# A change to a kernel

A Trainium2 kernel in raw Bass. Each change is traced through the code before it is run; then its result is given, and at the end why.

## The inputs

From the reference program:

~~~python
D_MODEL = 2048
BATCH = 1
SEQ = 256
DEPTH = 2
N_HEADS = 16
HEAD_DIM = D_MODEL // N_HEADS
BRANCH = N_HEADS * HEAD_DIM
PLE_DIM = 256
ROPE_THETA = 10000.0
SB_Q_BLOCK = 128
MOBA_BLOCK = 256
MOBA_TOPK = 3
MOBA_Q_CHUNK = 64
N_A = DEPTH // 2
N_B = DEPTH - N_A
DEEPNORM_ALPHA = (2.0 * DEPTH) ** 0.25
DEEPNORM_BETA = (8.0 * DEPTH) ** -0.25
LN_EPS = 1e-5
NEG_BIG = -1e30
kernel_name = 'yoco_stickbreak_moba_hybrid'
_drawn_inputs = setup_inputs
def setup_inputs(seed: int = 0) -> dict:
    key = jax.random.key(seed)
    ks = jax.random.split(key, 13)
    f32 = jnp.float32
    def nrm(k, shape, scale):
        return jax.random.normal(k, shape, f32) * scale
    return {
        'x': nrm(ks[0], (BATCH, SEQ, D_MODEL), 1.0),
        'p': nrm(ks[1], (DEPTH, BATCH, SEQ, PLE_DIM), 1.0),
        'w_in_a': nrm(ks[2], (N_A, D_MODEL, 4 * BRANCH), D_MODEL ** -0.5),
        'w_out_a': nrm(ks[3], (N_A, BRANCH, D_MODEL), BRANCH ** -0.5 * DEEPNORM_BETA),
        'w_kv': nrm(ks[4], (D_MODEL, 2 * BRANCH), D_MODEL ** -0.5),
        'ln_kv_g': 1.0 + nrm(ks[5], (D_MODEL,), 0.02),
        'ln_kv_b': nrm(ks[6], (D_MODEL,), 0.02),
        'w_in_b': nrm(ks[7], (N_B, D_MODEL, 2 * BRANCH), D_MODEL ** -0.5),
        'w_out_b': nrm(ks[8], (N_B, BRANCH, D_MODEL), BRANCH ** -0.5 * DEEPNORM_BETA),
        'ln_g': 1.0 + nrm(ks[9], (DEPTH, D_MODEL), 0.02),
        'ln_b': nrm(ks[10], (DEPTH, D_MODEL), 0.02),
        'w_ple': nrm(ks[11], (DEPTH, PLE_DIM, D_MODEL), PLE_DIM ** -0.5),
        'w_ple_gate': nrm(ks[12], (DEPTH, D_MODEL, D_MODEL), D_MODEL ** -0.5),
    }
def setup_inputs(seed=0):
    import zlib
    import numpy as np
    out = dict(_drawn_inputs(seed))
    spreads = {}
    factors = {'ln_kv_g': 8.0, 'ln_kv_b': 8.0}
    for name, (base, spread) in spreads.items():
        noise = np.random.default_rng([zlib.crc32(name.encode()), seed]).standard_normal(out[name].shape)
        drawn = base * np.exp(spread * noise) if base else spread * noise
        out[name] = jnp.asarray(drawn.astype(out[name].dtype))
    for name, factor in factors.items():
        out[name] = (out[name] * factor).astype(out[name].dtype)
    return out
~~~

## The kernel

This version passes the check below. Parts that the changes do not touch are left out, as marked.

~~~python
import math
from contextlib import ExitStack
import concourse.bass as bass
import numpy as np
from concourse import mybir
F32 = mybir.dt.float32
F32R = mybir.dt.float32r
BF16 = mybir.dt.bfloat16
ALU = mybir.AluOpType
ACT = mybir.ActivationFunctionType
AX = mybir.AxisListType
P = 128
NEG = -1e30
LN_EPS = 1e-5
COLS = 512
# ... lines 16 to 19 left out
def build(nc, xt, x, pt, w_in_a, w_out_a, w_kv, w_in_b, w_out_b, w_ple, w_ple_gate,
          ln_rows, ln_cols, rope, out):
    D, T = xt.shape
    TT = T // P
    KT = D // P
    DH = P
    HG = COLS // DH
    G = D // COLS
# ... lines 28 to 33 left out
    assert TT == 2 and PC == SPLITS and LAYERS == 2 and HG == 4 and G == 4
# ... lines 35 to 62 left out
    with ExitStack() as ctx:
        def sb(name, shape, dt=F32):
            return ctx.enter_context(nc.sbuf_tensor(name, [P, *shape], dt))
        def sem(name):
            return ctx.enter_context(nc.semaphore(name))
# ... lines 68 to 70 left out
        act0 = sb("act0", [2, KT, T], F32R)
# ... lines 72 to 75 left out
        q_parts = nc.alloc_sbuf_tensor_at("q_parts", [P, 2, HG, T], F32R, offset=big1_at)
        k_parts = nc.alloc_sbuf_tensor_at("k_parts", [P, 2, HG, P], F32R, offset=big1_at + 4 * 2 * HG * T)
        sp_parts = nc.alloc_sbuf_tensor_at("sp_parts", [P, 2, 2, 2, SC], F32R, offset=big1_at)
        w_parts = nc.alloc_sbuf_tensor_at("w_parts", [P, 2, 2, 2, T], F32R, offset=big1_at)
        heads = sb("heads", [3 * HG * T + 2 * 2 * SC])
# ... lines 81 to 84 left out
        stage = sb("stage", [HG * T])
        q1_parts = nc.alloc_sbuf_tensor_at("q1_parts", [P, 2, HG, P], F32R, offset=stage_at)
# ... lines 87 to 94 left out
        ln_col = sb("ln_col", [3, 2, KT])
# ... lines 96 to 104 left out
        aux = ctx.enter_context(nc.psum_tensor("aux", [P, 4 * COLS], F32))
        x2_spill = nc.dram_tensor("x2_spill", [T, D], F32).ap()
        tokens = "p (t n) -> p t n"
        qn, kn, vn_a, zn_a = (big0[:, i * TT * COLS:(i + 1) * TT * COLS].rearrange(tokens, t=TT)
                              for i in range(4))
        q_all = big0[:, :].rearrange("p (h t) -> p h t", t=T)
        sz_all = big1[:, :].rearrange("p (h t) -> p h t", t=T)
        x_raw = big1[:, :].rearrange("p (k t) -> p k t", t=T)
        res = [big1[:, :].rearrange(tokens, t=TT), big0[:, :].rearrange(tokens, t=TT)]
        ple = [big0[:, :].rearrange(tokens, t=TT), big1[:, :].rearrange(tokens, t=TT)]
        HT = HG * T
        kT = heads[:, 0:HT].rearrange("p (h t) -> p h t", t=T)
        qT = heads[:, HT:2 * HT].rearrange("p (h t) -> p h t", t=T)
        prob = heads[:, 2 * HT:2 * HT + 4 * SC].rearrange("p (b h c) -> p b h c", b=2, c=SC)
        gt = heads[:, 2 * HT + 4 * SC:].rearrange("p (h t) -> p h t", t=T)
        gain = heads[:, 0:D]
        offset = heads[:, D:2 * D]
        rope_tmp = heads[:, 0:HT].rearrange("p (t h d) -> p t h d", t=TT, d=DH)
        roped_out = heads[:, 2 * HT:3 * HT].rearrange("p (t h d) -> p t h d", t=TT, d=DH)
        roped_rows = heads[:, 2 * HT:3 * HT].rearrange(tokens, t=TT)
        stage_kt = stage[:, :].rearrange("p (k t) -> p k t", t=T)
        stage_tn = stage[:, :].rearrange(tokens, t=TT)
        p_raw = stage[:, 0:PIECE_K * T].rearrange("p (k t) -> p k t", t=T)
        neg_upper_raw, neg_ones_raw = stage[:, 0:P], stage[:, P:2 * P]
        k1_parts = act1[:, :, KT - HG:KT, :]
        w1_parts = k1_parts.rearrange("p s (b h) t -> p s b h t", b=2)
        p_act = act0[:, :, KT - PIECE_K:KT, :]
        aux_b = aux[:, :].rearrange("p (b n) -> p b n", n=COLS)
        aux_kt = [aux[:, 0:HT].rearrange("p (k t) -> p k t", t=T),
                  aux[:, HT:2 * HT].rearrange("p (k t) -> p k t", t=T)]
        def acc_of(parity):
            if isinstance(parity, int):
                return acc[:, parity * 2 * COLS:(parity + 1) * 2 * COLS].rearrange(tokens, t=TT)
            return acc[:, bass.ts(parity, 2 * COLS)].rearrange(tokens, t=TT)
        def quarter(ap, c):
            return ap[:, HG * c:HG * c + HG] if isinstance(c, int) else ap[:, bass.ds(c * HG, HG)]
        def columns(ap, c):
            return ap[:, :, COLS * c:COLS * c + COLS] if isinstance(c, int) else ap[:, :, bass.ts(c, COLS)]
        def scores_of(b):
            return aux_b[:, 2 * b:2 * b + 2, 0:SC]
        w_landed = [sem(f"dma_w_landed{i}") for i in range(RAWS)]
        x_landed = [sem(f"dma_x_landed{i}") for i in range(PC)]
        tables_landed = sem("dma_tables_landed")
        res_landed = [sem(f"dma_res_landed{i}") for i in range(G)]
        p_landed = sem("dma_p_landed")
        ln_rows_landed = sem("dma_ln_rows_landed")
        x2_spilled = sem("dma_x2_spilled")
        out_stored = sem("dma_out_stored")
        consts_done = sem("pool_consts_done")
        rstd_done = sem("pool_rstd_done")
        gained = sem("pool_gained")
        x1_ready = sem("pool_x1_ready")
        q_group_ready = sem("pool_q_group_ready")
# ... lines 158 to 163 stand in the diff
        abs_done = sem("act_abs_done")
        exp_done = sem("act_exp_done")
        ln_done = sem("act_ln_done")
        probs_raw = sem("act_probs_raw")
        w_ready = sem("act_w_ready")
        sp_hi = sem("act_sp_hi")
        q_hi = sem("act_q_hi")
        k_hi = sem("act_k_hi")
        v_hi = sem("act_v_hi")
        weights_hi = sem("act_weights_hi")
        sz_ready = sem("act_sz_ready")
        ple_evac = sem("act_ple_evac")
        sig_ready = sem("act_sig_ready")
        normed_1 = sem("act_normed_1")
        lo_ready = sem("dve_lo_ready")
        act_ready = sem("dve_operand_ready")
        p_ready = sem("dve_p_ready")
        chunk_evac = sem("dve_chunk_evac")
        tile_0_added = sem("dve_tile_0_added")
        masked = sem("dve_masked")
        sp_raw = sem("dve_sp_raw")
        sp_ready = sem("dve_sp_ready")
        sp_lo = sem("dve_sp_lo")
        q_lo = sem("dve_q_lo")
        k_lo = sem("dve_k_lo")
        v_lo = sem("dve_v_lo")
        weights_lo = sem("dve_weights_lo")
        gated = sem("dve_gated")
        rope_mul = sem("dve_rope_mul")
        roped = sem("dve_roped")
        neg_max_ready = sem("dve_neg_max_ready")
        inv_ready = sem("dve_inv_ready")
        probs_ready = sem("dve_probs_ready")
        stats_done = sem("dve_stats_done")
        moments_done = sem("dve_moments_done")
        var_done = sem("dve_var_done")
# ... lines 200 to 205 stand in the diff
        tile_0_done = sem("pe_tile_0_done")
        qT_psum = sem("pe_qT_psum")
        kT_psum = sem("pe_kT_psum")
        scores_ready = sem("pe_scores_ready")
        cum_ready = sem("pe_cum_ready")
        probsT_psum = sem("pe_probsT_psum")
        pv_done = sem("pe_pv_done")
        zT_psum = sem("pe_zT_psum")
        lnT_psum = sem("pe_lnT_psum")
        x2T_psum = sem("pe_x2T_psum")
        block = ctx.enter_context(nc.Block())
        @block.sync
        def _(sp):
            def load(n, r, matrix, j, c):
                rows = matrix[j * PIECE_K * P:(j + 1) * PIECE_K * P, :]
                cols = rows[:, c * COLS:(c + 1) * COLS] if isinstance(c, int) else rows[:, bass.ts(c, COLS)]
                if not isinstance(n, int) or n >= RAWS:
                    sp.wait_ge(lo_ready, n - RAWS + 1)
                sp.dma_start(raw[:, r % RAWS], cols.rearrange("(k p) n -> p k n", p=P)) \
                    .then_inc(w_landed[r % RAWS], 16)
            def load_chunk(n, base, matrix, c):
                for j in range(PC):
                    load(n + j, (base + j) % SPLITS, matrix, j, c)
            wa = w_in_a[0]
            for j in range(PC):
                sp.dma_start(x_raw[:, PIECE_K * j:PIECE_K * (j + 1), :],
                             xt[j * PIECE_K * P:(j + 1) * PIECE_K * P, :].rearrange("(k p) t -> p k t", p=P)) \
                    .then_inc(x_landed[j], 16)
                load(j, j, wa, j, 0)
            load_chunk(PC, 0, wa, G)
            with sp.Fori(0, G - 1) as g:
                n = g * (4 * PC) + 2 * PC
                load_chunk(n, 0, wa, g + 2 * G)
                load_chunk(n + PC, 0, wa, g + 3 * G)
                load_chunk(n + 2 * PC, 0, wa, g + 1)
                load_chunk(n + 3 * PC, 0, wa, g + 1 + G)
            load_chunk(N_OUT[0] - 2 * PC, 0, wa, 3 * G - 1)
            load_chunk(N_OUT[0] - PC, 0, wa, 4 * G - 1)
            def load_out_ple_gate(layer, w_out):
                n = N_OUT[layer]
                for i, (c, j) in enumerate(OUT_ORDER):
                    load(n + i, (n + i) % SPLITS, w_out, j, c)
                for c in range(G):
                    load(N_PLE[layer] + c, (N_PLE[layer] + c) % SPLITS, w_ple[layer], 0, c)
                with sp.Fori(0, G) as c:
                    load_chunk(c * PC + N_GATE[layer], N_GATE[layer], w_ple_gate[layer], c)
            load_out_ple_gate(0, w_out_a[0])
            with sp.Fori(0, 2 * G) as c:
                load_chunk(c * PC + N_Q, N_Q, w_in_b[0], c)
            with sp.Fori(0, G) as g:
# ... lines 256 to 269 left out
        def _(pool):
# ... lines 271 to 297 left out
            def gain_and_offset(layer):
                pool.wait_ge(ln_rows_landed, 32 * (layer + 1))
                for c in range(G):
                    x1 = columns(res[layer], c)
                    row = lambda r: r[:, c * COLS:(c + 1) * COLS].unsqueeze(1).broadcast_to((P, TT, COLS))
                    pool.wait_ge(lnT_psum, (2 * G if layer else 0) + c + 1)
# ... lines 304 to 311 left out
            pool.dma_start(ln_col[:, :, :, :], ln_cols).then_inc(tables_landed, 16)
# ... lines 313 to 338 left out
        def _(act):
# ... lines 340 to 352 left out
            def operand_hi(dst, src, c):
                nc.scalar.activation(quarter(dst[:, 0], c), src, ACT.Copy).then_inc(act_hi, 1)
            def copy_qT(k, dst):
                act.wait_ge(qT_psum, k + 1)
                nc.scalar.activation(dst, aux_kt[0], ACT.Copy, scale=SCALE).then_inc(qT_ready, 1)
            def q_copies(k):
                act.wait_ge(qT_psum, k + 1)
                nc.scalar.activation(qT[:, :, P:T], aux_kt[0][:, :, P:T], ACT.Copy, scale=SCALE).then_inc(qT_ready, 1)
                nc.scalar.activation(q_parts[:, 0], aux_kt[0], ACT.Copy, scale=SCALE).then_inc(q_hi, 1)
            def k_copies(k):
                act.wait_ge(kT_psum, k + 1)
                nc.scalar.activation(kT[:, :, P:T], aux_kt[1][:, :, P:T], ACT.Copy).then_inc(kT_ready, 1)
                nc.scalar.activation(k_parts[:, 0], aux_kt[1][:, :, 0:P], ACT.Copy).then_inc(k_hi, 1)
# ... lines 366 to 372 left out
            def k_copies_b(k):
                act.wait_ge(kT_psum, k + 1)
                nc.scalar.activation(kT[:, :, 0:P], aux_kt[1][:, :, 0:P], ACT.Copy).then_inc(kT_ready, 1)
                nc.scalar.activation(k1_parts[:, 0], aux_kt[1], ACT.Copy).then_inc(k_hi, 1)
# ... lines 377 to 382 left out
            def exp_abs(k, b):
# ... lines 384 to 386 left out
                nc.scalar.activation(prob[:, b], prob[:, b], ACT.Exp, scale=-1.0).then_inc(exp_done, 1)
            def log_1p(k):
                for b in range(2):
                    act.wait_ge(exp_done, k * 2 + (b + 1))
                    nc.scalar.activation(prob[:, b], prob[:, b], ACT.Ln, bias=1.0).then_inc(ln_done, 1)
# ... lines 392 to 406 left out
            def softmax_exp(k, b):
                act.wait_ge(neg_max_ready, (k - G) * 2 + (b + 1))
                for t in range(TT):
                    for h in range(2):
                        lo, hi = (0, P) if t == 0 else (P, SC)
                        i = 2 * t + h
                        last = nc.scalar.activation(prob[:, b, h, lo:hi], aux_b[:, 2 * b + h, lo:hi], ACT.Exp,
                                                    bias=neg_max[:, b, i:i + 1],
                                                    accum_out=row_sum[:, b, i:i + 1])
                last.then_inc(probs_raw, 1)
            def probsT_copies(k, b):
                act.wait_ge(probsT_psum, (k - G) * 2 + (b + 1))
                s = scores_of(b)
                nc.scalar.activation(prob[:, b, :, T:SC], s[:, :, T:SC], ACT.Copy).then_inc(w_ready, 1)
                nc.scalar.activation(w1_parts[:, 0, b], s[:, :, 0:T], ACT.Copy).then_inc(weights_hi, 1)
            for j in range(PC):
                act.wait_ge(x_landed[j], 16)
                part = slice(PIECE_K * j, PIECE_K * (j + 1))
                nc.scalar.activation(act0[:, 0, part], x_raw[:, part], ACT.Copy).then_inc(act_hi, 1)
                split(j, j)
            act.wait_ge(consts_done, 12)
            nc.scalar.activation(neg_upper[:, :], neg_upper_raw, ACT.Copy)
            nc.scalar.activation(neg_ones[:, :], neg_ones_raw, ACT.Copy).then_inc(masks_done, 1)
            def after_k(k):
                return {4: [lambda: q_copies(k)]}
            def after_v(k):
                return {2: [lambda: k_copies(k)], 4: [lambda: exp_abs(k, 0)],
                        5: [lambda: exp_abs(k, 1), lambda: log_1p(k)],
                        6: [lambda: softplus_hi(k, 0)], 7: [lambda: softplus_hi(k, 1), lambda: values_hi(k)]}
            def after_z(k):
                return {3: [lambda: stick_weights(k, 0)],
                        4: [lambda: stick_weights(k, 1), lambda: stick_weights_hi(k, 0)],
                        5: [lambda: stick_weights_hi(k, 1)]}
            def gate_group(k):
                return {2: [lambda: silu_z_group(k)], 3: [lambda: gated_hi(k, k)]}
            pieces(0, 0)
            pieces(PC, 0, after_k(0))
            with act.Fori(0, G - 1) as g:
                n = g * (4 * PC) + 2 * PC
                pieces(n, 0, after_v(g))
                pieces(n + PC, 0, after_z(g))
                pieces(n + 2 * PC, 0, gate_group(g))
                pieces(n + 3 * PC, 0, after_k(g + 1))
            pieces(N_OUT[0] - 2 * PC, 0, after_v(G - 1))
            pieces(N_OUT[0] - PC, 0, after_z(G - 1))
            def split_p(layer):
                act.wait_ge(p_landed, 16 * (layer + 1))
                act.wait_ge(piece_used, N_OUT[layer])
                nc.scalar.activation(p_act[:, 0], p_raw, ACT.Copy).then_inc(p_hi, 1)
            def ple_out(layer, c):
                act.wait_ge(piece_used, N_PLE[layer] + c + 1)
                src = (aux if c < 2 else acc)[:, (c % 2) * 2 * COLS:(c % 2 + 1) * 2 * COLS]
                nc.scalar.activation(columns(ple[layer], c), src.rearrange(tokens, t=TT), ACT.Copy) \
                    .then_inc(ple_evac, 1)
            def normalise(k, src, dst):
                act.wait_ge(shift_done, k + 1)
                nc.scalar.activation(dst[:, 1], src[:, 1], ACT.Identity, bias=shift[:, 1:2],
                                     scale=rstd[:, 1:2]).then_inc(normed_1, 1)
# ... lines 465 to 470 stand in the diff
                    act.wait_ge(x2_ready, c + layer * G)
                if layer == 0 and not isinstance(c, int):
                    act.wait_ge(x2T_psum, c)
                nc.scalar.activation(stage_tn, acc_of(parity), ACT.Sigmoid).then_inc(sig_ready, 1)
            def x2_hi(c):
                act.wait_ge(x2T_psum, c + 1)
                operand_hi(act1, aux_kt[0], c)
            def out_ple_gate(layer, after_out):
# ... lines 479 to 488 stand in the diff
                    2: full_step[2:3]})
                n = N_GATE[layer]
                pieces(n, n, {PC - 1: [lambda: sigmoid_gate(layer, 0, 0)]}, before={0: full_step[3:4]})
                with act.Fori(1, G - layer) as c:
                    pieces(c * PC + n, n, ({3: [lambda: x2_hi(c - 1)]} if layer == 0 else {})
                           | {PC - 1: [lambda: sigmoid_gate(layer, c, c % 2)]})
                if layer:
                    for t in range(TT):
                        act.wait_ge(*((tile_0_done, LAYERS + 1) if t == 0 else (piece_used, PIECES)))
                        act.wait_ge(x2_ready, 2 * G - 1)
                        nc.scalar.activation(stage_tn[:, t], acc_of((G - 1) % 2)[:, t], ACT.Sigmoid) \
                            .then_inc(sig_ready, 1)
            out_ple_gate(0, gate_group(G - 1))
            def ln_hi(c):
                full_hi(c + G, c)
            def normalise_x2(c):
                normalise(1, columns(res[0], c), v_or_z)
            pieces(N_Q, N_Q, {2: [lambda: x2_hi(G - 1)], 3: [lambda: normalise_x2(0)], 6: [lambda: ln_hi(0)]})
            with act.Fori(1, G) as c:
                pieces(c * PC + N_Q, N_Q, {2: [lambda: copy_qT(c + (G - 1), quarter(q_all, c - 1))],
                                           3: [lambda: normalise_x2(c)], 5: [lambda: ln_hi(c)]})
            pieces(N_Z, N_Z, {2: [lambda: copy_qT(2 * G - 1, quarter(q_all, G - 1))]})
            act.wait_ge(x2_spilled, 16 * G)
            with act.Fori(1, G) as c:
                pieces(c * PC + N_Z, N_Z,
                       {2: [lambda: silu_z(c + (G - 1), quarter(sz_all, c - 1), aux_kt[0])]})
            act.wait_ge(act_ready, S_KV + G)
            pieces(N_KV, N_KV, {2: [lambda: silu_z(2 * G - 1, quarter(sz_all, G - 1), aux_kt[0])],
                                5: [lambda: queries_hi_b(G)]})
            def after_v_b(k, n):
                return {2: [lambda: k_copies_b(k)], 4: [lambda: softmax_exp(k, 0)],
                        5: [lambda: softmax_exp(k, 1)], 7: [lambda: values_hi_b(k, n + PC)]}
            def after_k_b(k):
                return {0: [lambda: probsT_copies(k, 0)], 1: [lambda: probsT_copies(k, 1)],
                        4: [lambda: gated_hi(k, k - G)]}
            with act.Fori(0, G - 1) as g:
                n = g * (2 * PC) + (N_KV + PC)
                pieces(n, N_KV, after_v_b(g + G, n))
                pieces(n + PC, N_KV, after_k_b(g + G) | {5: [lambda: queries_hi_b(g + (G + 1))]})
            pieces(N_OUT[1] - PC, N_KV, after_v_b(2 * G - 1, N_OUT[1] - PC))
            out_ple_gate(1, after_k_b(2 * G - 1))
        @block.vector
        def _(dve):
            def split(n, r):
                dve.wait_ge(hi_ready, n + 1)
                nc.vector.tensor_tensor(w_lo[:, r], raw[:, r % RAWS], w_hi[:, r].bitcast(F32), ALU.subtract) \
                    .then_inc(lo_ready, 1)
            def pieces(n, base, after=None, count=PC, before=None):
                for j in range(count):
                    for step in (before or {}).get(j, ()):
# ... lines 539 to 543 left out
            def operand_lo(s, dst, src, c):
                dve.wait_ge(act_hi, s + 1)
# ... lines 546 to 550 left out
            def softplus(k, b):
# ... lines 552 to 555 left out
                for h in range(2):
                    diagonal = prob[:, b, h].rearrange("p (s c) -> p s c", c=P)[:, 0:3:2]
                    last = nc.vector.tensor_tensor(diagonal, diagonal,
                                                   past[:, :].unsqueeze(1).broadcast_to((P, 2, P)), ALU.mult)
                last.then_inc(sp_ready, 1)
# ... lines 561 to 567 left out
            def queries_lo(k):
                dve.wait_ge(q_hi, k + 1)
                nc.vector.scalar_tensor_tensor(out=q_parts[:, 1], in0=aux_kt[0], scalar=SCALE,
                                               in1=q_parts[:, 0].bitcast(F32), op0=ALU.mult, op1=ALU.subtract) \
                    .then_inc(q_lo, 1)
            def keys_lo(k):
                dve.wait_ge(k_hi, k + 1)
                nc.vector.tensor_tensor(k_parts[:, 1], aux_kt[1][:, :, 0:P], k_parts[:, 0].bitcast(F32),
# ... lines 576 to 596 left out
            for j in range(PC):
                dve.wait_ge(act_hi, j + 1)
                part = slice(PIECE_K * j, PIECE_K * (j + 1))
                nc.vector.tensor_tensor(act0[:, 1, part], x_raw[:, part], act0[:, 0, part].bitcast(F32),
# ... lines 601 to 616 left out
            def gate_steps(k):
                return {2: [lambda: gate_group(k, k, gt)], 3: [lambda: gated_lo(k, k, k + S_OUT[0])]}
            dve.wait_ge(consts_done, 12)
            pieces(0, 0, chunk_end(0, 0, qn))
            pieces(PC, 0, k_steps(0, PC))
            with dve.Fori(0, G - 1) as g:
                n = g * (4 * PC) + 2 * PC
                pieces(n, 0, v_steps(g, n))
                pieces(n + PC, 0, z_steps(g, n + PC))
                pieces(n + 2 * PC, 0, gate_steps(g) | chunk_end(n + 2 * PC, 0, qn))
                pieces(n + 3 * PC, 0, k_steps(g + 1, n + 3 * PC))
            n = N_OUT[0] - 2 * PC
            pieces(n, 0, v_steps(G - 1, n))
            pieces(n + PC, 0, z_steps(G - 1, n + PC))
            def add_residual(layer, c, used):
                dve.wait_ge(piece_used, N_OUT[layer] + used)
                dve.wait_ge(res_landed[c], 16 * (layer + 1))
                r = columns(res[layer], c)
                nc.vector.scalar_tensor_tensor(out=r, in0=r, scalar=ALPHA, in1=acc_of(c % 2),
                                               op0=ALU.mult, op1=ALU.add).then_inc(chunk_evac, 1)
                dve.wait_ge(chunk_evac, C_OUT[layer] + c + 1)
                statistics(r, c)
            def add_last_residual(layer):
                c = G - 1
                dve.wait_ge(res_landed[c], 16 * (layer + 1))
                r = columns(res[layer], c)
                for t, (done, count, added) in enumerate((
                        (tile_0_done, layer + 1, tile_0_added),
                        (piece_used, N_PLE[layer], chunk_evac))):
                    dve.wait_ge(done, count)
                    nc.vector.scalar_tensor_tensor(out=r[:, t], in0=r[:, t], scalar=ALPHA, in1=acc_of(c % 2)[:, t],
                                                   op0=ALU.mult, op1=ALU.add).then_inc(added, 1)
                    dve.wait_ge(added, layer + 1 if t == 0 else C_OUT[layer] + G)
                    stat = nc.vector.bn_stats(stats[:, t, c, :], r[:, t])
                stat.then_inc(stats_done, 1)
            def statistics(r, c):
                for t in range(TT):
                    s = stats[:, t, c, :] if isinstance(c, int) else stats[:, t, bass.ds(c, 1), :]
                    last = nc.vector.bn_stats(s, r[:, t])
                last.then_inc(stats_done, 1)
            def find_shift(k):
                dve.wait_ge(stats_done, G * (k + 1))
                for t in range(TT):
                    last = nc.vector.bn_aggr(moments[:, t], stats[:, t])
                last.then_inc(moments_done, 1)
                dve.wait_ge(moments_done, k + 1)
                nc.vector.tensor_scalar(var_eps[:, :], moments[:, :, 1], LN_EPS, None, ALU.add).then_inc(var_done, 1)
                dve.wait_ge(rstd_done, k + 1)
                nc.vector.scalar_tensor_tensor(out=shift[:, :], in0=moments[:, :, 0], scalar=-1.0, in1=rstd[:, :],
                                               op0=ALU.mult, op1=ALU.mult).then_inc(shift_done, 1)
                dve.wait_ge(shift_done, k + 1)
# ... lines 668 to 674 stand in the diff
                    if isinstance(c, int):
# ... lines 676 to 683 stand in the diff
                dve.wait_ge(p_hi, layer + 1)
                nc.vector.tensor_tensor(p_act[:, 1], p_raw, p_act[:, 0].bitcast(F32), ALU.subtract) \
                    .then_inc(p_ready, 1)
            def add_ple(layer, c):
                e = c + layer * G
                r = columns(res[layer], c)
                dve.wait_ge(sig_ready, e + 1)
                dve.wait_ge(ple_evac, G * (layer + 1))
                nc.vector.tensor_tensor(stage_tn, stage_tn, columns(ple[layer], c), ALU.mult).then_inc(chunk_evac, 1)
                dve.wait_ge(chunk_evac, c + (C_GATE[layer] + 1))
                dve.wait_ge(x1_ready, e + 1)
                if layer:
                    nc.vector.tensor_tensor(r, r, stage_tn, ALU.add).then_inc(x2_ready, 1)
                else:
                    nc.vector.tensor_tensor(stage_tn, r, stage_tn, ALU.add).then_inc(x2_sum, 1)
                    dve.wait_ge(x2_sum, e + 1)
                    nc.vector.tensor_scalar(r, stage_tn, 1.0, None, ALU.mult).then_inc(x2_ready, 1)
                    statistics(stage_tn, c)
            def x2_lo(c):
                operand_lo(c + S_X2, act1, aux_kt[0], c)
            def out_ple_gate(layer, after_out):
                n = N_OUT[layer]
                s = S_GATE[layer]
# ... lines 707 to 713 stand in the diff
                               if c < G - 1}
                       | {G * PC - 1: [lambda: add_last_residual(layer), lambda: find_shift(2 * layer)]
                          + [lambda r=r: normalise(r, r) for r in x1] + turned[0]})
                pieces(N_PLE[layer], N_PLE[layer], count=G,
                       before={0: turned[1], 2: turned[2]})
                n = N_GATE[layer]
                pieces(n, n, {PC - 1: [lambda: add_ple(layer, 0)]}, before={0: turned[3]})
                with dve.Fori(1, G - layer) as c:
                    pieces(c * PC + n, n, ({3: [lambda: x2_lo(c - 1)]} if layer == 0 else {})
                           | {PC - 1: [lambda: add_ple(layer, c)]})
                if layer:
                    c = G - 1
                    dve.wait_ge(ple_evac, 2 * G)
                    dve.wait_ge(x1_ready, 2 * G)
                    for t in range(TT):
                        r, gate = columns(res[1], c)[:, t], stage_tn[:, t]
                        dve.wait_ge(sig_ready, 2 * G + t)
                        nc.vector.tensor_tensor(gate, gate, columns(ple[1], c)[:, t], ALU.mult) \
                            .then_inc(chunk_evac, 1)
                        dve.wait_ge(chunk_evac, C_GATE[1] + G + t)
                        nc.vector.tensor_tensor(r, r, gate, ALU.add).then_inc(x2_ready, 1)
            out_ple_gate(0, gate_steps(G - 1))
            def rotate(n_end, parity):
                dve.wait_ge(piece_used, n_end)
                src = acc_of(parity).rearrange("p t (h d) -> p t h d", d=DH)
                first, second = src[:, :, :, 0:HALF], src[:, :, :, HALF:DH]
                cos, sin = (cos_sin[:, i].unsqueeze(2).broadcast_to((P, TT, HG, HALF)) for i in range(2))
                nc.vector.tensor_tensor(roped_out[:, :, :, 0:HALF], first, cos, ALU.mult)
                nc.vector.tensor_tensor(roped_out[:, :, :, HALF:DH], second, cos, ALU.mult)
                nc.vector.tensor_tensor(rope_tmp[:, :, :, 0:HALF], second, sin, ALU.mult).then_inc(rope_mul, 1)
                nc.vector.tensor_tensor(rope_tmp[:, :, :, HALF:DH], first, sin, ALU.mult).then_inc(chunk_evac, 1)
            def rotate_end(k, c_evac):
                dve.wait_ge(rope_mul, k + 1)
                dve.wait_ge(chunk_evac, c_evac)
                nc.vector.tensor_tensor(roped_out[:, :, :, 0:HALF], roped_out[:, :, :, 0:HALF],
                                        rope_tmp[:, :, :, 0:HALF], ALU.subtract)
                nc.vector.tensor_tensor(roped_out[:, :, :, HALF:DH], roped_out[:, :, :, HALF:DH],
                                        rope_tmp[:, :, :, HALF:DH], ALU.add).then_inc(roped, 1)
            def q_end(c, parity):
                return {PC - 1: [lambda: rotate(c * PC + (N_Q + PC), parity),
                                 lambda: rotate_end(c, c + (C_Q + 1))]}
            def normalise_x2(c):
                normalise(columns(res[0], c), v_or_z)
            def ln_quarter(c):
                return [lambda: full_quarter(c + G, c, 1, 2, c + S_KV), lambda: full_lo(c + S_KV, c)]
            dve.wait_ge(tables_landed, 32)
            pieces(N_Q, N_Q, {2: [lambda: x2_lo(G - 1), lambda: find_shift(1), lambda: normalise_x2(0)],
                               6: ln_quarter(0)} | q_end(0, 0))
            with dve.Fori(1, G) as c:
                pieces(c * PC + N_Q, N_Q, {3: [lambda: normalise_x2(c)], 5: ln_quarter(c)} | q_end(c, c % 2))
# ... lines 764 to 770 left out
            def row_max(k, b):
# ... lines 772 to 774 left out
                for t, (lo, hi) in enumerate(((0, P), (P, SC))):
                    last = nc.vector.tensor_reduce(out=neg_max[:, b, 2 * t:2 * t + 2],
                                                   in_=aux_b[:, 2 * b:2 * b + 2, lo:hi],
                                                   axis=AX.X, op=ALU.max, negate=True)
                last.then_inc(neg_max_ready, 1)
            def divide(k, b):
# ... lines 781 to 784 left out
                for t, (lo, hi) in enumerate(((0, P), (P, SC))):
                    part = prob[:, b, :, lo:hi]
                    last = nc.vector.tensor_tensor(
                        part, part, row_sum[:, b, 2 * t:2 * t + 2].unsqueeze(2).broadcast_to((P, 2, hi - lo)),
                        ALU.mult)
                last.then_inc(probs_ready, 1)
# ... lines 791 to 794 left out
            def keys_lo_b(k):
                dve.wait_ge(k_hi, k + 1)
                nc.vector.tensor_tensor(k1_parts[:, 1], aux_kt[1], k1_parts[:, 0].bitcast(F32),
# ... lines 798 to 825 left out
        def _(pe):
            def piece(n, r, operand, tiles, out_banks, first, final, by_token=False):
                pe.wait_ge(lo_ready, n + 1)
                order = [(i, t) for i in range(PIECE_K) for t in range(TT)]
                for i, t in sorted(order, key=lambda it: it[1]) if by_token else order:
                    hi, lo = (operand[:, s, tiles[i], t * P:(t + 1) * P] for s in range(2))
# ... lines 832 to 839 left out
            def chunk(n, base, operand, parity, c, quarters=None, after=None, last=False):
                if not isinstance(c, int) or c >= 2:
                    pe.wait_ge(chunk_evac, c - 1)
                for j in range(PC):
                    if quarters == S_X:
                        pe.wait_ge(act_ready, j + 1)
                    elif quarters is not None and j % 2 == 0:
                        pe.wait_ge(act_ready, quarters + j // 2 + 1)
                    piece(n + j, (base + j) % SPLITS, operand, range(PIECE_K * j, PIECE_K * (j + 1)),
                          acc_of(parity), j == 0, j == PC - 1, by_token=last and j == PC - 1)
                    for step in (after or {}).get(j, ()):
                        step()
            def transposes(src, dst, signal):
                for i in range(HG):
# ... lines 854 to 856 left out
                mm.then_inc(signal, 1)
            def q_turn(k, c):
# ... lines 859 to 861 left out
                transposes(qn, aux_kt[0], qT_psum)
            def k_turn(k, c):
                pe.wait_ge(chunk_evac, c + 1)
                transposes(kn, aux_kt[1], kT_psum)
# ... lines 866 to 902 left out
            def z_turn(k, c):
                pe.wait_ge(chunk_evac, c + 1)
                for i in range(HG):
                    for t in range(TT):
                        bank = aux_b[:, 2 * (i // 2) + 1]
                        at = (i % 2) * T + t * P
                        mm = nc.tensor.transpose(bank[:, at:at + P], zn_a[:, t, i * P:(i + 1) * P], ident[:, :])
                mm.then_inc(zT_psum, 1)
            def after_k(k, c):
                return {4: [lambda: q_turn(k, c - 1)]}
            def after_v(k, c):
                return {2: [lambda: k_turn(k, c - 1)], 4: [lambda: key_scores(k, 0)],
                        5: [lambda: key_scores(k, 1)]}
            def after_z(k, c):
                return {2: [lambda: cumulate(k, 0)], 3: [lambda: cumulate(k, 1)],
                        6: [lambda: weigh_values(k, 0, c - 1, v_parts, vn_a, w_parts)],
                        7: [lambda: weigh_values(k, 1, c - 1, v_parts, vn_a, w_parts)]}
            def z_step(k, c):
                return {2: [lambda: z_turn(k, c)]}
            pe.wait_ge(consts_done, 3)
            for _ in range(WARM_UPS):
                nc.tensor.matmul(aux[:, 0:P], neg_ones_raw, neg_ones_raw, start=True, stop=True)
            pe.wait_ge(consts_done, 12)
            chunk(0, 0, act0, 0, 0, quarters=S_X)
            chunk(PC, 0, act0, 1, 1, after=after_k(0, 1))
            pe.wait_ge(masks_done, 1)
            with pe.Fori(0, G - 1) as g:
                n = g * (4 * PC) + 2 * PC
                c = g * 4 + 2
                chunk(n, 0, act0, 0, c, after=after_v(g, c))
                chunk(n + PC, 0, act0, 1, c + 1, after=after_z(g, c + 1))
                chunk(n + 2 * PC, 0, act0, 0, c + 2, after=z_step(g, c + 1))
                chunk(n + 3 * PC, 0, act0, 1, c + 3, after=after_k(g + 1, c + 3))
            c = C_OUT[0] - 2
            chunk(c * PC, 0, act0, 0, c, after=after_v(G - 1, c))
            chunk((c + 1) * PC, 0, act0, 1, c + 1, after=after_z(G - 1, c + 1))
            def ln_turn(k, c, pair, layer, src):
                pe.wait_ge(normed_0, k + 1)
                pe.wait_ge(normed_1, k + 1)
                transposes(src if c is None else columns(src, c), aux_kt[pair], lnT_psum)
            def out_projection(layer, after_out):
                for i, (c, j) in enumerate(OUT_ORDER):
                    n = N_OUT[layer] + i
                    if j == 0:
                        pe.wait_ge(chunk_evac, C_OUT[layer] + c - 1)
                    if c == 0 and j % 2 == 0:
                        pe.wait_ge(act_ready, S_OUT[layer] + j // 2 + 1)
                    piece(n, n % SPLITS, act1, range(PIECE_K * j, PIECE_K * (j + 1)), acc_of(c % 2),
                          j == 0, j == PC - 1, by_token=i == G * PC - 1)
                    for step in after_out.get(i, ()):
                        step()
            def ple_and_gate(layer):
                k = 2 * G * layer
                s = S_GATE[layer]
                def turn(i):
                    if i < 2:
# ... lines 959 to 964 stand in the diff
                    n = N_PLE[layer] + c
                    if c >= 2:
                        pe.wait_ge(chunk_evac, C_OUT[layer] + c + 1)
                    banks = acc_of(c % 2) if c >= 2 else \
                        aux[:, c * 2 * COLS:(c + 1) * 2 * COLS].rearrange(tokens, t=TT)
                    piece(n, n % SPLITS, act0, range(KT - PIECE_K, KT), banks, True, True)
                    if c >= 1:
                        turn(c - 1)
                n, c0 = N_GATE[layer], C_GATE[layer]
                pe.wait_ge(ple_evac, layer * G + G - 1)
                chunk(n, n, act0, 0, c0, quarters=s, after={1: [lambda: turn(3)]})
                pe.wait_ge(ple_evac, layer * G + G)
                with pe.Fori(1, G - layer) as c:
                    chunk(c * PC + n, n, act0, c % 2, c + c0,
                          after={3: [lambda: x2_turn(c - 1)]} if layer == 0 else None)
                if layer:
                    c = G - 1
                    chunk(c * PC + n, n, act0, c % 2, c + c0, last=True)
            def x2_turn(c):
                pe.wait_ge(x2_ready, c + 1)
                pe.wait_ge(act_ready, c + S_X2)
                transposes(stage_tn, aux_kt[0], x2T_psum)
            out_projection(0, z_step(G - 1, C_OUT[0] - 1))
            ple_and_gate(0)
            def ln_step(c):
                if not isinstance(c, int):
                    pe.wait_ge(full_ready, c + G)
                ln_turn(c + G, None, 1, 0, v_or_z)
            def q_turn_b(c):
                pe.wait_ge(roped, c + 1)
                if isinstance(c, int) and c == 0:
                    pe.wait_ge(act_ready, S_X2 + G)
                else:
                    pe.wait_ge(qT_ready, c + G)
                transposes(roped_rows, aux_kt[0], qT_psum)
            def z_turn_b(c):
                pe.wait_ge(chunk_evac, c + (C_Z + 1))
                pe.wait_ge(sz_ready, c + G)
                transposes(v_or_z, aux_kt[0], zT_psum)
            def k_turn_b(k):
                pe.wait_ge(roped, k + 1)
                pe.wait_ge(gated, k)
                transposes(roped_rows, aux_kt[1], kT_psum)
            def query_scores(k, b):
                pe.wait_ge(kT_ready, k + 1)
                pe.wait_ge(q_group_ready, (k - G) + 1)
                pe.wait_ge(q_lo, k + 1)
                pe.wait_ge(k_lo, k + 1)
                for h in (2 * b, 2 * b + 1):
                    s = aux_b[:, h]
                    nc.tensor.matmul(s[:, 0:P], qT[:, h, 0:P], kT[:, h, 0:P], start=True, stop=True,
# ... lines 1016 to 1041 left out
            chunk(N_KV, N_KV, act0, 0, C_KV, quarters=S_KV, after={2: [lambda: z_turn_b(G - 1)]})
            pe.wait_ge(sz_ready, 2 * G)
            with pe.Fori(0, G - 1) as g:
                n = g * (2 * PC) + (N_KV + PC)
                c = g * 2 + (C_KV + 1)
                chunk(n, N_KV, act0, 1, c, after=after_v_b(g + G))
                chunk(n + PC, N_KV, act0, 0, c + 1, after=after_k_b(g + G, c))
            c = C_OUT[1] - 1
            chunk(N_OUT[1] - PC, N_KV, act0, 1, c, after=after_v_b(2 * G - 1))
            out_projection(1, after_k_b(2 * G - 1, c))
            ple_and_gate(1)
def kernel(x, p, w_in_a, w_out_a, w_kv, ln_kv_g, ln_kv_b, w_in_b, w_out_b, ln_g, ln_b, w_ple, w_ple_gate):
# ... lines 1054 to 1057 left out
    tiles = d // P
    half = P // 2
    inv_freq = np.float32(10000.0) ** (-np.arange(half, dtype=np.float32) / np.float32(half))
# ... lines 1061 to 1064 left out
    arrays = {
# ... lines 1066 to 1072 left out
        "ln_cols": np.ascontiguousarray(by_feature.reshape(3, 2, tiles, P).transpose(3, 0, 1, 2)),
        "rope": np.ascontiguousarray(rope.reshape(2, seq // P, P, half).transpose(2, 0, 1, 3)),
# ... lines 1075 to 1083 left out
~~~

## The check

Each version is built for the chip and then run in the instruction-level simulator with its race detector on. The run must end, and the outputs must be finite and agree with the reference within bounds. A version can fail by a data race, a semaphore race, a deadlock, NaN or inf, wrong values, a read of memory that it has not written, or a refusal by the build. The simulator fills memory that was never written with NaN and refuses most reads of bytes that still belong to an earlier tile.

## Change 1, to the kernel above

~~~diff
--- before.py
+++ after.py
@@ -158,6 +158,7 @@
         masks_done = sem("act_masks_done")
         hi_ready = sem("act_hi_ready")
         act_hi = sem("act_operand_hi")
+        affine_half = sem("act_affine_half")
         p_hi = sem("act_p_hi")
         qT_ready = sem("act_qT_ready")
         kT_ready = sem("act_kT_ready")
@@ -200,6 +201,7 @@
         shift_done = sem("dve_shift_done")
         normed_0 = sem("dve_normed_0")
         full_ready = sem("dve_full_ready")
+        full_half = sem("dve_full_half")
         x2_sum = sem("dve_x2_sum")
         x2_ready = sem("dve_x2_ready")
         piece_used = sem("pe_piece_used")
@@ -465,6 +467,16 @@
             def full_hi(k, c):
                 act.wait_ge(full_ready, k + 1)
                 operand_hi(act0, stage_kt, c)
+            def affine_hi(layer, c):
+                act.wait_ge(lnT_psum, 2 * G * layer + c + 1)
+                for tiles, signal in (((2, 3), affine_half), ((0, 1), act_hi)):
+                    if signal is act_hi:
+                        act.wait_ge(full_half, layer * G + c + 1)
+                    for i in tiles:
+                        g, b = (ln_col[:, layer, j, HG * c + i:HG * c + i + 1] for j in range(2))
+                        last = nc.scalar.activation(act0[:, 0, HG * c + i], aux_kt[c % 2][:, i], ACT.Identity,
+                                                    bias=b, scale=g)
+                    last.then_inc(signal, 1)
             def sigmoid_gate(layer, c, parity):
                 act.wait_ge(piece_used, c * PC + (N_GATE[layer] + PC))
                 if not isinstance(c, int) or c + layer > 0:
@@ -479,10 +491,9 @@
                 n = N_OUT[layer]
                 pieces(n, n, after_out | {12: [lambda: split_p(layer)]}, G * PC)
                 n = N_PLE[layer]
-                k = 2 * G * layer
                 x1 = [columns(res[layer], c) for c in range(G)]
                 ple_step, full_step = ([lambda c=c: ple_out(layer, c) for c in range(G)],
-                                       [lambda c=c: full_hi(k + c, c) for c in range(G)])
+                                       [lambda c=c: affine_hi(layer, c) for c in range(G)])
                 pieces(n, n, count=G, before={
                     0: ple_step[0:1] + [lambda r=r: normalise(2 * layer, r, r) for r in x1]
                     + ple_step[1:2] + full_step[0:1] + ple_step[2:3] + full_step[1:2] + ple_step[3:4],
@@ -668,7 +679,7 @@
             def normalise(src, dst):
                 nc.vector.tensor_scalar(dst[:, 0], src[:, 0], rstd[:, 0:1], shift[:, 0:1],
                                         ALU.mult, ALU.add).then_inc(normed_0, 1)
-            def full_quarter(k, c, pair, which, s):
+            def full_quarter(k, c, pair, which, s, half=None):
                 dve.wait_ge(lnT_psum, k + 1)
                 dve.wait_ge(act_ready, s)
                 for i in range(HG):
@@ -676,8 +687,13 @@
                         g, b = (ln_col[:, which, s, HG * c + i:HG * c + i + 1] for s in range(2))
                     else:
                         g, b = (ln_col[:, which, s, bass.ds(c * HG + i, 1)] for s in range(2))
+                    if half is not None and i == 2:
+                        last.then_inc(full_half, 1)
+                        dve.wait_ge(affine_half, half + 1)
                     last = nc.vector.tensor_scalar(stage_kt[:, i], aux_kt[pair][:, i], g, b, ALU.mult, ALU.add)
                 last.then_inc(full_ready, 1)
+                if half is not None:
+                    dve.wait_ge(full_ready, k + 1)
             def full_lo(s, c):
                 operand_lo(s, act0, stage_kt, c)
             def split_p(layer):
@@ -707,7 +723,7 @@
                 k = 2 * G * layer
                 ends = {OUT_ORDER.index((c, PC - 1)): c for c in range(G)}
                 x1 = [columns(res[layer], c) for c in range(G)]
-                turned = [[lambda c=c: full_quarter(k + c, c, c % 2, layer, s + c), lambda c=c: full_lo(s + c, c)]
+                turned = [[lambda c=c: full_quarter(k + c, c, c % 2, layer, s + c, layer * G + c), lambda c=c: full_lo(s + c, c)]
                           for c in range(G)]
                 pieces(n, n, after_out | {12: [lambda: split_p(layer)]}, G * PC,
                        before={i: [lambda c=c, i=i: add_residual(layer, c, i + 1)] for i, c in ends.items()
@@ -959,6 +975,7 @@
                         pe.wait_ge(ple_evac, layer * G + i + 1)
                     else:
                         pe.wait_ge(full_ready, k + i - 1)
+                        pe.wait_ge(act_hi, s + i - 1)
                     ln_turn(k + i, i, i % 2, layer, res[layer])
                 pe.wait_ge(p_ready, layer + 1)
                 for c in range(G):
~~~

### Trace

1. Hunks in order.
 - Two semaphores: `affine_half` (ACT increments) and `full_half` (DVE increments).
 - ACT gains `affine_hi(layer, c)`. It reads `aux_kt[c % 2]` and `ln_col`, writes `act0[:, 0, HG*c+i]` tiles 2,3 then 0,1, and increments `affine_half`, then `act_hi`.
 - ACT `out_ple_gate` drops `k`; `full_step` uses `affine_hi`.
 - DVE `full_quarter` gains `half`: an increment of `full_half` after tile 1, a wait on `affine_half` before tile 2, and a wait on its own `full_ready` at the end.
 - `turned` passes `layer * G + c`.
 - PE `turn(i)`, i ≥ 2, also waits `act_hi` at `s + i - 1`.

2. Geometry. T = 256, HG = 4, KT = 16. `HT` is 1024 fp32, so `aux_kt[0]` is columns 0–1023 (banks 0,1) and `aux_kt[1]` is banks 2,3. Tiles 0,1 of a pair fill the first bank (512 columns) and tiles 2,3 the second. Four quarters at two pieces each give PC = 8 and PIECE_K = 2.

3. Do ACT and DVE meet in one bank? The Trainium skill's PSUM page says two engines in one bank and quadrant collide, reads against reads included. Take c = 0: ACT reads bank 1 (tiles 2,3) while DVE reads bank 0 (tiles 0,1). ACT enters bank 0 only after `act.wait_ge(full_half, layer * G + c + 1)`, value 1, which tile 1's instruction raises on completion. DVE enters bank 1 only after `dve.wait_ge(affine_half, half + 1)`, value 1, which ACT's tile 3 raises. Both queues are strict FIFO by the skill, and each signal hangs on the last access of its half. For c = 1 the banks are 2 and 3 and the counts 2; layer 1, c = 3 gives `half` = 7 and both counts 8. The accesses stay disjoint.

4. Can PE overwrite a pair while ACT still reads it? Formerly `full_ready` covered the only reader. Now `turn(2)` refills pair 0 and waits `full_ready` k+1 and `act_hi` s+1. Quarter 0's level is fixed by `full_lo(s + c, c)`, whose `operand_lo` waits `act_hi` s+c+1, so s+1 is quarter 0 complete. `turn(3)` waits s+2, quarter 1. Quarters 0 and 1 are thus protected. The next writer of pair 0 after quarter 2 is `x2_turn(0)`, with `act_ready` S_X2, and the gate chunk before it waited `act_ready` up to s+4; each `act_ready` follows its `full_lo`, hence `act_hi`. Pair 1's next writer, `ln_step(0)`, comes later on the same PE stream, past the same waits.

5. Does ACT overwrite `act0` too early? `full_hi` used to wait `full_ready`; `affine_hi` starts at `lnT_psum` 2G·layer+c+1. The dangerous bytes are `p_act = act0[:, :, KT - PIECE_K:KT, :]`, tiles 14,15, which are precisely tiles 2,3 of quarter 3, written first. For c = 3 the level comes from `turn(3)`, issued as `after={1: ...}` in the gate chunk, behind all four PLE pieces. The skill says matmuls complete in program order, so those reads are over. Quarters 0–2 hold tiles 0–11, last read by the z chunk (layer 0) or the KV chunks (layer 1), also earlier on PE. DVE's read of `p_act[:, 0]` ended before `p_ready`, which PE waited for.

6. `ln_col` is a new read for ACT, with no `tables_landed` wait in the printed helper. Could it read before the load? DVE's printed `dve.wait_ge(tables_landed, 32)` stands after layer 0, so whatever orders DVE's existing layer-0 read lies partly in left-out lines. Before `affine_hi(0, 0)`, ACT runs `normalise(2 * layer, r, r)`, which waits `shift_done`; DVE increments that after all its earlier waits, `rstd_done` included. Between that and DVE's first `ln_col` read the remaining outside wait is `lnT_psum`, which ACT takes as well. ACT therefore inherits any order DVE has there. The unseen origin stays unjudged.

7. `stage_kt`. `act_hi` no longer implies that tiles 2,3 of the stage were written, since ACT's last half needs only `full_half`. `full_lo` reads the whole stage, but the new `dve.wait_ge(full_ready, k + 1)` precedes it. Reuse: `full_quarter(c+1)` waits `act_ready` s+c+1, after `full_lo(c)`. ACT's later Sigmoid into `stage_tn` waits for gate piece 8, which itself needed `act_ready` s+4.

8. Deadlock? The ACT order before PLE piece 0 is ple 0, normalises, ple 1, affine 0, ple 2, affine 1, ple 3. PE's is piece 0, piece 1, turn 0 (`ple_evac` 1), piece 2, turn 1 (`ple_evac` 2), piece 3, turn 2, gate pieces 0 and 1, turn 3. ACT's ple 1 needs piece 1 and affine 0 needs turn 0: both come without DVE's quarter. DVE enters `turned[0]` after `normalise`, raises `full_half` without waiting for `affine_half`, and ACT raises `affine_half` without waiting for `full_half`; the handshake has no cycle. Affine 1 needs turn 1, ahead of piece 3; ple 3 needs piece 3, ahead of turn 2. Then affine 2 meets `turned[2]` before step 2 on both engines, and affine 3 meets `turned[3]` before gate step 0; turn 3 needs `act_hi` s+2, already produced. The body of `pieces` is left out, but neither engine's step positions move.

9. Semaphore counts. `act_hi` still rises once per quarter and only from ACT; `affine_half` and `full_half` have one producer each, 4 per layer. In `full_quarter`, `last` at i = 2 is tile 1, and `full_ready` goes on tile 3, so no instruction carries both. `ln_quarter` passes no `half` and keeps `full_hi`, with its own `full_ready` counts.

10. Values and legality. ACT computes scale·x + bias into F32R; DVE stores x·g + b and subtracts ACT's hi, so hi + lo restores DVE's value up to the split's rounding, even where the two differ in a last bit. Identity with `[P,1]` bias and scale is the form `normalise` uses. `layer` selects the same `ln_col` rows as `which`. No remaining printed use of ACT's removed `k` is left; `s` exists in `ple_and_gate`.

11. Weighing: no fault follows from the printed lines. The riskiest access is ACT's PSUM read of a pair that PE will refill, closed by `pe.wait_ge(act_hi, s + i - 1)`; next is the early write over `p_act`, closed by `turn(3)` following the PLE pieces. The forecast is a pass, with residual doubt over left-out lines.

Verdict before the run: it passes the check (chance of passing: 90 in 100).

### Result

The version passed the check. It also gave the right result on a Trainium2 chip.

## Why change 1 passed

A near version failed with a data race:

~~~text
PsumBankConflict: PSUM bank conflict (core 0): DVE READ(aux) and the earlier Activation READ(aux) both use PSUM bank 4, partitions 0-31, and nothing orders them: the earlier instruction is Activation instruction #263 and engine DVE is only synchronized with Activation instructions through #257.
Prior Instruction I-1709 : ACT Activation out=[dt.float32r@act0_set+256:[[8192, 128], [1, 256]]] in=[dt.float32@aux_set+256:[[2048, 128], [1, 256]], dt.float32@ln_col_set+17:[[96, 128], [1, 1]], dt.float32@ln_col_set+1:[[96, 128], [1, 1]], 0] func=ActivationFunctionType.Identity 
[cut]
~~~

From that version to this one (the hunks that bear on the fault; 2 others are left out):

~~~diff
--- before.py
+++ after.py
@@ -468,9 +470,12 @@
             def affine_hi(layer, c):
                 act.wait_ge(lnT_psum, 2 * G * layer + c + 1)
-                for i in range(HG):
-                    g, b = (ln_col[:, layer, j, HG * c + i:HG * c + i + 1] for j in range(2))
-                    last = nc.scalar.activation(act0[:, 0, HG * c + i], aux_kt[c % 2][:, i], ACT.Identity,
-                                                bias=b, scale=g)
-                last.then_inc(act_hi, 1)
+                for tiles, signal in (((2, 3), affine_half), ((0, 1), act_hi)):
+                    if signal is act_hi:
+                        act.wait_ge(full_half, layer * G + c + 1)
+                    for i in tiles:
+                        g, b = (ln_col[:, layer, j, HG * c + i:HG * c + i + 1] for j in range(2))
+                        last = nc.scalar.activation(act0[:, 0, HG * c + i], aux_kt[c % 2][:, i], ACT.Identity,
+                                                    bias=b, scale=g)
+                    last.then_inc(signal, 1)
             def sigmoid_gate(layer, c, parity):
                 act.wait_ge(piece_used, c * PC + (N_GATE[layer] + PC))
@@ -675,5 +680,5 @@
                 nc.vector.tensor_scalar(dst[:, 0], src[:, 0], rstd[:, 0:1], shift[:, 0:1],
                                         ALU.mult, ALU.add).then_inc(normed_0, 1)
-            def full_quarter(k, c, pair, which, s):
+            def full_quarter(k, c, pair, which, s, half=None):
                 dve.wait_ge(lnT_psum, k + 1)
                 dve.wait_ge(act_ready, s)
@@ -683,6 +688,11 @@
                     else:
                         g, b = (ln_col[:, which, s, bass.ds(c * HG + i, 1)] for s in range(2))
+                    if half is not None and i == 2:
+                        last.then_inc(full_half, 1)
+                        dve.wait_ge(affine_half, half + 1)
                     last = nc.vector.tensor_scalar(stage_kt[:, i], aux_kt[pair][:, i], g, b, ALU.mult, ALU.add)
                 last.then_inc(full_ready, 1)
+                if half is not None:
+                    dve.wait_ge(full_ready, k + 1)
             def full_lo(s, c):
                 operand_lo(s, act0, stage_kt, c)
@@ -714,5 +724,5 @@
                 ends = {OUT_ORDER.index((c, PC - 1)): c for c in range(G)}
                 x1 = [columns(res[layer], c) for c in range(G)]
-                turned = [[lambda c=c: full_quarter(k + c, c, c % 2, layer, s + c), lambda c=c: full_lo(s + c, c)]
+                turned = [[lambda c=c: full_quarter(k + c, c, c % 2, layer, s + c, layer * G + c), lambda c=c: full_lo(s + c, c)]
                           for c in range(G)]
                 pieces(n, n, after_out | {12: [lambda: split_p(layer)]}, G * PC,
~~~

Once ACT and DVE both read `aux_kt[c % 2]` after the same `lnT_psum` count, the change could most easily break inside a PSUM bank. In the near version ACT ran `for i in range(HG)` with no wait against DVE. Its message gives Activation #263 reading `aux_set+256`, with `ln_col_set+1` and `ln_col_set+17`: tile 1 of quarter 0, layer 0. It reports bank 4, the first bank of `aux`. The DVE instruction is cut from the message and is likely one of the first two tiles in `full_quarter`.

The Trainium skill's PSUM page states the deciding rule, and the message agrees: two engines may not access one bank and quadrant at once, reads against reads included.

Here ACT takes tiles 2,3 first while DVE takes 0,1. `act.wait_ge(full_half, layer * G + c + 1)` bars ACT from the first bank until DVE's tile 1 completes. `dve.wait_ge(affine_half, half + 1)` bars DVE from the second bank until ACT's tile 3 completes. Neither engine waits for the other's signal before raising its own, so the exchange itself cannot lock.

The trace in hindsight. The forecast was right. Step 3 decided it: the same bank hazard as the message, closed by the two waits; its counts, 1 for the first quarter and 8 for layer 1's last, recount correctly. The trace's bank numbers count within `aux`; the message's bank 4 is its first bank. 

Step 6 left the origin of the `ln_col` order to left-out lines, and step 8 left the body of `pieces` unread. The pass settles both for the simulator: no race on `ln_col` and no deadlock were reported. The correct chip result agrees but does not by itself prove every ordering. Step 4's refill guard, `pe.wait_ge(act_hi, s + i - 1)`, stands in both versions; dropping it is not run.

To carry over. When a second engine starts reading a PSUM operand that another engine already reads, check bank by bank that waits keep the two apart, even though both only read. Then check that the waits form no cycle, as here, where each engine raises its signal before it waits on the other's.
